# A change to a kernel

A Trainium2 kernel in raw Bass. Each change is traced through the code before it is run; then its result is given, and at the end why.

## The inputs

From the reference program:

~~~python
D_MODEL = 1024
BATCH = 1
SEQ = 256
DEPTH = 1
MEM_LEN = 256
MOBA_HEADS = D_MODEL // 128
MOBA_HEAD_DIM = 64
MOBA_WIDTH = MOBA_HEADS * MOBA_HEAD_DIM
MOBA_BLOCK = 256
MOBA_TOPK = 3
MOBA_Q_CHUNK = 32
GLA_HEADS = 4
GLA_VAL_DIM = (D_MODEL // 2) // GLA_HEADS
GLA_KEY_DIM = GLA_VAL_DIM // 2
GLA_K_WIDTH = GLA_HEADS * GLA_KEY_DIM
GLA_V_WIDTH = GLA_HEADS * GLA_VAL_DIM
GLA_GATE_RANK = 16
GLA_GATE_TEMP = 16.0
GLA_CHUNK = 64
MIX_WIDTH = MOBA_WIDTH + GLA_V_WIDTH
IN_SPLITS = (MOBA_WIDTH, MOBA_WIDTH, MOBA_WIDTH, GLA_K_WIDTH, GLA_K_WIDTH, GLA_V_WIDTH, GLA_V_WIDTH, GLA_GATE_RANK)
IN_WIDTH = 3 * MOBA_WIDTH + 2 * GLA_K_WIDTH + 2 * GLA_V_WIDTH + GLA_GATE_RANK
XATTN_HEADS = 4
XATTN_HEAD_DIM = D_MODEL // XATTN_HEADS
D_FF = 4 * D_MODEL
LN_EPS = 1e-5
RMS_EPS = 1e-6
DEEPNORM_ALPHA = (2.0 * DEPTH) ** 0.25
DEEPNORM_BETA = (8.0 * DEPTH) ** -0.25
kernel_name = "hymba_moba_gla_deepnorm_layer"
_drawn_inputs = setup_inputs
def setup_inputs(seed: int = 0) -> dict:
    key = jax.random.key(seed)
    ks = jax.random.split(key, 32)
    f32 = jnp.float32
    def nrm(k, shape, fan_in, gain=1.0):
        return jax.random.normal(k, shape, f32) * (gain * fan_in ** -0.5)
    L = DEPTH
    b = DEEPNORM_BETA
    in_gains = (1.0, 1.0, b, 1.0, 1.0, b, 1.0, 1.0)
    pieces = [nrm(ks[10 + i], (L, D_MODEL, w), D_MODEL, g) for i, (w, g) in enumerate(zip(IN_SPLITS, in_gains))]
    w_in = jnp.concatenate(pieces, axis=-1)
    xkv = jnp.concatenate([nrm(ks[20], (L, D_MODEL, D_MODEL), D_MODEL), nrm(ks[21], (L, D_MODEL, D_MODEL), D_MODEL, b)], axis=-1)
    return {
        "x": jax.random.normal(ks[0], (BATCH, SEQ, D_MODEL), f32),
        "mem": jax.random.normal(ks[1], (BATCH, MEM_LEN, D_MODEL), f32),
        "w_in": w_in,
        "w_gate_up": nrm(ks[2], (L, GLA_GATE_RANK, GLA_K_WIDTH), GLA_GATE_RANK),
        "b_gate": 0.1 * jax.random.normal(ks[3], (L, GLA_K_WIDTH), f32),
        "gla_norm_g": 1.0 + 0.02 * jax.random.normal(ks[4], (L, GLA_VAL_DIM), f32),
        "w_mix_o": nrm(ks[5], (L, MIX_WIDTH, D_MODEL), MIX_WIDTH, b),
        "ln1_g": 1.0 + 0.02 * jax.random.normal(ks[6], (L, D_MODEL), f32),
        "ln1_b": 0.02 * jax.random.normal(ks[7], (L, D_MODEL), f32),
        "w_xq": nrm(ks[8], (L, D_MODEL, D_MODEL), D_MODEL),
        "w_xkv": xkv,
        "w_xo": nrm(ks[9], (L, D_MODEL, D_MODEL), D_MODEL, b),
        "ln2_g": 1.0 + 0.02 * jax.random.normal(ks[22], (L, D_MODEL), f32),
        "ln2_b": 0.02 * jax.random.normal(ks[23], (L, D_MODEL), f32),
        "w_ff1": nrm(ks[24], (L, D_MODEL, D_FF), D_MODEL, b),
        "w_ff2": nrm(ks[25], (L, D_FF, D_MODEL), D_FF, b),
        "ln3_g": 1.0 + 0.02 * jax.random.normal(ks[26], (L, D_MODEL), f32),
        "ln3_b": 0.02 * jax.random.normal(ks[27], (L, D_MODEL), f32),
    }
def setup_inputs(seed=0):
    import zlib
    import numpy as np
    out = dict(_drawn_inputs(seed))
    spreads = {}
    factors = {'w_gate_up': 2.839,
     'b_gate': 7.089,
     'gla_norm_g': 25.296,
     'ln1_g': 2.716,
     'ln1_b': 2.861,
     'ln2_g': 7.664,
     'ln2_b': 7.863,
     'ln3_g': 7.821,
     'ln3_b': 8.73}
    for name, (base, spread) in spreads.items():
        noise = np.random.default_rng([zlib.crc32(name.encode()), seed]).standard_normal(out[name].shape)
        drawn = base * np.exp(spread * noise) if base else spread * noise
        out[name] = __import__('jax').numpy.asarray(drawn.astype(out[name].dtype))
    for name, factor in factors.items():
        out[name] = (out[name] * factor).astype(out[name].dtype)
    return out
~~~

## The kernel

This version passes the check below. Parts that the changes do not touch are left out, as marked.

~~~python
from contextlib import ExitStack
import numpy as np
import concourse.bass as bass
from concourse import mybir
D = 1024
S = 256
P = 128
HA, DA = 8, 64
HG, DK, DV = 4, 64, 128
CHUNK = 64
RANK = 16
HX, DX = 4, 256
# ... lines 13 to 15 left out
ALPHA = 2.0 ** 0.25
QA, KA, VA, QG, KG, VG, RG, GL = 0, 512, 1024, 1536, 1792, 2048, 2560, 3072
LEVELS = [64, 32, 16, 8, 4, 2, 1]
SLOPES = [2.0 ** (-8.0 * (h + 1) / HA) for h in range(HA)]
LN3_COLS = 704
# ... lines 21 to 27 stand in the diff
    c[:, C_ID:C_ID + P] = np.eye(P)
    q, k = np.arange(P)[:, None], np.arange(S)[None, :]
    c[:, C_DIST:C_DIST + P] = np.where(k[:, :P] <= q, k[:, :P] - q, MASKED)
    c[:, C_DIST + P:C_DIST + 3 * P] = np.where(k <= q + P, k - q - P, MASKED)
    s, t = np.arange(P)[:, None], np.arange(P)[None, :]
    for n, w in enumerate(LEVELS):
# ... lines 34 to 36 left out
CHUNKS = [
    ("w_in", "cols", QG), ("w_in", "cols", QA), ("w_in", "cols", KA), ("w_in", "cols", VA),
    ("w_in", "cols", VG), ("w_in", "cols", RG),
    ("w_xkv", "cols", 0), ("w_xkv", "cols", 512), ("w_xkv", "cols", 1024),
    ("w_mix_o", "rows", 0), ("w_mix_o", "rows", 512),
    ("w_xkv", "cols", 1536),
    ("w_xq", "cols", 0), ("w_xq", "cols", 512),
# ... lines 44 to 47 left out
C_LAST = C_LOOP + 2 * (G - 2)
MEM_CHUNK = 6
def unit(chunk, half):
    return 1 + 2 * chunk + half + (chunk >= MEM_CHUNK)
MEM_UNIT = unit(MEM_CHUNK, 0) - 1
# ... lines 53 to 58 stand in the diff
    return u + 1 - EARLY - sum(v <= u for v in POOL_UNITS)
def raw_count(u):
    return 16 * (u // RAW + (u % RAW >= EARLY))
FRONT_FILLS = (
    [("glr", 4), ("qg", 0), ("kg", 1), ("z", 5), ("qa0", 2), ("qa1", 3), ("ka0", 0), ("ka1", 1), ("va0", 2)]
# ... lines 64 to 75 left out
)
FILL = {}
for _name, _bank in FRONT_FILLS:
    FILL[_name] = (_bank, sum(b == _bank for b, _ in FILL.values()))
CHUNK_END = {0: "kg", 1: "qa1", 2: "ka1", 3: "va1", 4: "vg1", 5: "rg1", 6: "xk1", 7: "xk3", 8: "xv01",
# ... lines 81 to 87 stand in the diff
    weights = {"w_in": w_in, "w_xkv": w_xkv, "w_mix_o": w_mix_o, "w_xq": w_xq, "w_xo": w_xo}
    ln_rows = [(ln1_g, ln1_b), (ln2_g, ln2_b), (ln3_g, ln3_b)]
    ctx = ExitStack()
    with ctx:
        def sb(name, shape, dt=f32):
            return ctx.enter_context(nc.sbuf_tensor(name, shape, dt))
        def sem(name):
            return ctx.enter_context(nc.semaphore(name))
        raw = sb("raw", [P, RAW, 2048])
        w_hi = sb("w_hi", [P, 2, 2, 2048], f32r)
        w_lo = sb("w_lo", [P, 2, 2, 2048], f32r)
        actA_hi = sb("actA_hi", [P, 8, S], f32r)
        actA_lo = sb("actA_lo", [P, 8, S], f32r)
        actB_hi = sb("actB_hi", [P, 8, S], f32r)
# ... lines 102 to 109 stand in the diff
        negmax = sb("negmax", [P, 2 * HA])
        sums = sb("sums", [P, 2 * HA])
        rsums = sb("rsums", [P, 2 * HA])
        diag = sb("diag", [P, 8])
        ssq = sb("ssq", [P, 8])
        meansq = sb("meansq", [P, 8])
        rms = sb("rms", [P, 8])
        minus_half = sb("minus_half", [P, 8])
        stats = sb("stats", [P, 3, 2, 2, 6])
        mv = sb("mv", [P, 3, 2, 2])
        vareps = sb("vareps", [P, 3, 2, 1])
        rstd = sb("rstd", [P, 3, 2, 1])
        cmax = sb("cmax", [P, 2 * HX])
        cneg = sb("cneg", [P, 2 * HX])
        csum = sb("csum", [P, 2 * HX])
        crec = sb("crec", [P, 2 * HX])
        with ExitStack() as first:
            const = first.enter_context(nc.sbuf_tensor("const", [P, N_CONST], f32))
            probs = first.enter_context(nc.sbuf_tensor("probs", [P, HA * 384], f32))
            probsT = first.enter_context(nc.sbuf_tensor("probsT", [P, HA * 384], f32))
            qk = first.enter_context(nc.sbuf_tensor("qk", [P, 2048], f32))
# ... lines 131 to 135 left out
        again = sb("again", [P, N_CONST + 2 * HA * 384 + 2048 + 2048 + 2560 + 1536 + 512 + 512], f32r)
        at = dict(const=0, probs=N_CONST)
        at["probsT"] = at["probs"] + HA * 384
# ... lines 139 to 144 left out
        def shared(name, a, b):
            return again[:, at[name] + a:at[name] + b]
        ident = const[:, C_ID:C_ID + P]
        qaT = qk[:, 0:1024].rearrange("p (m s) -> p m s", m=4)
# ... lines 149 to 158 left out
        memkT = probs[:, 0:2048].rearrange("p (m s) -> p m s", m=8)
        lng = probs[:, 2048:3072]
# ... lines 161 to 163 left out
        mem_hi_pieces = [shared("att", 0, 512), shared("att", 512, 1024), shared("att", 1024, 1536),
                         shared("reset", 0, 512), shared("qkdiag", 0, 512), shared("gla", 2048, 2560),
                         shared("const", C_DIST, C_DIST + 512), shared("const", C_DIST + 512, C_DIST + 1024)]
        mem_pieces = [memkT[:, 2 * h:2 * h + 2, :].rearrange("p m s -> p (m s)") for h in range(HX)] \
            + [memv[:, m, c * 512:(c + 1) * 512] for c in range(2) for m in range(2)]
        mem_lo_pieces = [shared("probs", 512 * h, 512 * h + 512) for h in range(HX)] \
            + [shared("probsT", m * D + c * 512, m * D + (c + 1) * 512) for c in range(2) for m in range(2)]
        cq_hi, cq_lo = shared("values", 0, 2048).rearrange("p (m s) -> p m s", m=8), actB_lo
        cprobsT_hi = shared("gla", 0, 2048).rearrange("p (h m s) -> p h m s", h=HX, m=2)
        cprobsT_lo = actB_hi[:].rearrange("p (h m) s -> p h m s", h=HX)
# ... lines 174 to 179 stand in the diff
        bank_full = [sem(f"bank_full{b}") for b in range(8)]
        bank_free = [sem(f"bank_free{b}") for b in range(8)]
# ... lines 182 to 188 stand in the diff
        wglr_in, wgu_in, const_in, small_in, x_in = map(sem, ("wglr_in", "wgu_in", "const_in", "small_in", "x_in"))
        ln_in = [sem(f"ln_in{n}") for n in range(3)]
        out_done = sem("out_done")
        dve_link, act_link, pool_link = sem("dve_link"), sem("act_link"), sem("pool_link")
        zabs_done, softplus_done, cum_done = map(sem, ("zabs_done", "softplus_done", "cum_done"))
        reset_done, att_zeroed, headsel_done, half_done = map(sem, ("reset_done", "att_zeroed", "headsel_done", "half_done"))
        lev_q_zeroed = sem("lev_q_zeroed")
        bias_done, score_done, exp_done, prob_done = map(sem, ("bias_done", "score_done", "exp_done", "prob_done"))
        mix_hi = sem("mix_hi")
        expr_done, gate_done = sem("expr_done"), sem("gate_done")
        expo_done, decay_done, lev_done, qkdiag_done = map(sem, ("expo_done", "decay_done", "lev_done", "qkdiag_done"))
        ssq_done, meansq_done, rms_done, glao_done = map(sem, ("ssq_done", "meansq_done", "rms_done", "glao_done"))
        var_done, rstd_done, ln_done = map(sem, ("var_done", "rstd_done", "ln_done"))
        centred, rest_done = sem("centred"), sem("rest_done")
        yT_lo = sem("yT_lo")
        xT_hi = sem("xT_hi")
        cneg_done, cexp_done, cprob_done = map(sem, ("cneg_done", "cexp_done", "cprob_done"))
        mem_hi, mem_lo = sem("mem_hi"), sem("mem_lo")
        cq_hi_done, cT_hi_done = sem("cq_hi_done"), sem("cT_hi_done")
        cross_hi = sem("cross_hi")
        sq_done, hid_hi, hid_lo = map(sem, ("sq_done", "hid_hi", "hid_lo"))
        def wait_full(eng, name):
            b, before = FILL[name]
            eng.wait_ge(bank_full[b], before + 1)
            return bank[b]
        def freed(name):
            return bank_free[FILL[name][0]]
# ... lines 216 to 224 stand in the diff
                eng.wait_ge(lo_done, lo_count(u))
        def early(act_part, w_part):
            return [act_part[:].rearrange("p a s -> p (a s)"), w_part[:, 0, 0, :], w_part[:, 0, 1, :]]
        def half_view(u):
            return raw[:, u % RAW, :]
        block = ctx.enter_context(nc.Block())
        @block.sync
        def _(sp):
            def chunk_source(c, half):
                name, kind, at = CHUNKS[c]
                w = weights[name]
                if kind == "cols":
                    return w[half * 512:(half + 1) * 512, at:at + 512].rearrange("(a p) n -> p a n", p=P)
                return w[at + half * 256:at + (half + 1) * 256, :].rearrange("(a p) n -> p a n", p=P)
# ... lines 239 to 246 stand in the diff
                    load(unit(c, half), chunk_source(c, half), 4 if CHUNKS[c][1] == "cols" else 2)
            def load_ln(n):
# ... lines 249 to 260 stand in the diff
                load_chunk(c)
            load(MEM_UNIT, memT.rearrange("(a p) s -> p a s", p=P), 8)
            load_chunk(6)
            sp.dma_start(X[:], x.rearrange("(t p) n -> p t n", p=P)).then_inc(x_in, 16)
            load_chunk(7)
# ... lines 266 to 268 left out
            sp.wait_ge(bank_full[FILL["pv1"][0]], FILL["pv1"][1] + 1)
# ... lines 270 to 273 left out
            def load_ff1(u, g):
                sp.dma_start(raw[:, u % RAW, :].rearrange("p (a n) -> p a n", a=4),
                             ff1_src[u % 2][:, :, bass.ds(g * 512, 512)]).then_inc(raw_in[u % RAW], 16)
            def load_ff2(u, g):
                sp.dma_start(raw[:, u % RAW, :].rearrange("p (a n) -> p a n", a=2),
                             w_ff2[bass.ds(g * 512 + (u % 2) * 256, 256), :].rearrange("(a p) n -> p a n", p=P))\
                    .then_inc(raw_in[u % RAW], 16)
            for c, source, g in ((C_FF1_0, load_ff1, 0), (C_FF1_1, load_ff1, 1), (C_FF2_0, load_ff2, 0)):
                for half in range(2):
                    u = unit(c, half)
                    wait_lo(sp, u - RAW)
                    source(u, g)
                if c == C_FF1_0:
                    sp.wait_ge(ln_done, 4)
                    load_ln(1)
            u0 = unit(C_LOOP, 0)
            with sp.Fori(0, G // 2 - 1) as i:
                for n in range(4):
                    for half in range(2):
                        k = 2 * n + half
                        sp.wait_ge(lo_done, i * 8 + lo_count(u0 + k - RAW))
# ... lines 295 to 298 left out
            for half in range(2):
                u = unit(C_LAST, half)
                wait_lo(sp, u - RAW)
                load_ff2(u, G - 1)
            sp.wait_ge(ln_done, 8)
            load_ln(2)
            for t in range(2):
                half = (LN3_COLS, D)[t] // 2
                for n in range(2):
                    sp.wait_ge(ln_done, 8 + 2 * t + n + 1)
                    cols = slice(n * half, (n + 1) * half)
                    sp.dma_start(out[t * P:(t + 1) * P, cols], X[:, t, cols]).then_inc(out_done, 16)
                if t == 0:
                    sp.wait_ge(rest_done, 1)
                    sp.dma_start(out[0:P, LN3_COLS:], X[:, 0, LN3_COLS:]).then_inc(out_done, 16)
            sp.wait_ge(out_done, 80)
        @block.gpsimd
        def _(pool):
# ... lines 317 to 319 left out
            pool.memset(reset[:, :].rearrange("p (c s) -> p c s", s=CHUNK)[:, :, 0:1], 0.0).then_inc(reset_done, 1)
            pool.memset(headsel[:], 0.0).then_inc(pool_link, 1)
            pool.wait_ge(pool_link, 2)
            pool.memset(headsel[0:64, 0:1], 1.0).then_inc(headsel_done, 1)
# ... lines 324 to 329 stand in the diff
                                   SLOPES[h] * DA ** 0.5, None, ALU.mult).then_inc(bias_done, 1)
            wait_out(pool, "qg")
            wait_out(pool, "kg")
            pool.tensor_tensor(qkdiag[:], qgT, kgT, ALU.mult).then_inc(qkdiag_done, 1)
# ... lines 334 to 345 left out
            for n in range(len(LEVELS) + 1):
# ... lines 347 to 352 left out
                if n >= 2:
                    b, before = FILL[f"lv{n - 2}"]
                    pool.wait_ge(bank_full[b], before + 1)
                if n < 2:
                    pool.wait_ge(bank_full[FILL["score7"][0]], FILL["score7"][1] + 1)
# ... lines 358 to 374 left out
            for n in range(3):
# ... lines 376 to 380 left out
                for t in range(2):
# ... lines 382 to 384 left out
                    if n == 1:
                        wait_out(pool, f"yt{t}1")
                        pool.wait_ge(xT_hi, 2 * t + 6)
                        sl = (slice(None), slice(4, 8), slice(t * P, (t + 1) * P))
                        pool.tensor_tensor(actA_lo[sl], yT_half[t], actA_hi[sl].bitcast(f32), ALU.subtract)\
                            .then_inc(yT_lo, 1)
                    if n == 2 and t == 0:
                        v, rest = X[:, t, LN3_COLS:], slice(LN3_COLS, D)
                        pool.wait_ge(ln_in[2], 32)
                        pool.wait_ge(rstd_done, 5)
                        pool.tensor_scalar(v, v, mv[:, n, t, 0:1], rstd[:, n, t, :], ALU.subtract, ALU.mult)\
# ... lines 396 to 401 left out
        def _(act):
            def hi(u, dst, chunk=None):
                act.wait_ge(raw_in[u % RAW], raw_count(u))
                if chunk is not None and chunk >= 2:
# ... lines 406 to 410 left out
                    else:
                        act.wait_ge(bank_full[3], FF_BASE[3] + 1)
                act.copy(dst, half_view(u)).then_inc(hi_done, 1)
            def hi_half(c, half):
                hi(unit(c, half), w_hi[:, c % 2, half, :], c)
            def evacuate(name, dst, scale=None):
                b = wait_full(act, name)
# ... lines 418 to 447 stand in the diff
            def exps(h):
                for t, (a, b) in enumerate(((0, P), (P, 3 * P))):
                    if t == 0:
                        act.wait_ge(score_done, h + 1)
                    else:
                        wait_out(act, f"score{h}")
                    v = probs[:, h * 384 + a:h * 384 + b]
                    act.activation(v, v, ACT.Exp, bias=negmax[:, 2 * h + t:2 * h + t + 1], scale=-1.0,
                                   accum_out=sums[:, 2 * h + t:2 * h + t + 1]).then_inc(exp_done, 1)
            def transposed(h):
                b = wait_full(act, f"pt{h}")
                act.copy(probsT[:, h * 384:(h + 1) * 384], b[:, 0:384]).then_inc(freed(f"pt{h}"), 1)
            hi_half(4, 0)
            evacuate("va0", va[:, 0, :])
            exps(0)
            exps(1)
            hi_half(4, 1)
            exps(2)
            exps(3)
            evacuate("va1", va[:, 1, :])
            hi_half(5, 0)
            evacuate("vg0", vg[:, 0, :])
            exps(4)
            exps(5)
            hi_half(5, 1)
            exps(6)
            exps(7)
            evacuate("vg1", vg[:, 1, :])
# ... lines 476 to 478 left out
            hi_half(6, 0)
# ... lines 480 to 487 left out
            def mix(n, name):
                b = wait_full(act, name)
                if name.startswith("pv"):
                    dst = actA_hi[:, 2 * n:2 * n + 2, :]
                else:
                    dst = actA_hi[:, 4:8, (n - 2) * P:(n - 1) * P]
                act.copy(dst, b[:, :].rearrange("p (m s) -> p m s", m=dst.shape[1])).then_inc(mix_hi, 1)
# ... lines 495 to 497 left out
            act.copy(diag[:], b[:, 0:8]).then_inc(freed("diag"), 1)
# ... lines 499 to 521 left out
            for r in range(2):
                b = wait_full(act, f"off{r}")
                act.copy(attoff.rearrange("p (f r) s -> p f r s", r=2)[:, :, r, :],
                         b[:, 0:S].rearrange("p (f s) -> p f s", f=2)).then_inc(freed(f"off{r}"), 1)
# ... lines 526 to 538 left out
            def piece(k, name=None):
                if name is None:
                    wait_full(act, "av1")
                    wait_out(act, "lv6")
                    src = mem_pieces[k]
                else:
                    src = wait_full(act, name)[:, :]
                act.copy(mem_hi_pieces[k], src).then_inc(mem_hi, 1)
# ... lines 547 to 561 left out
            def cq(h):
                b = wait_full(act, f"xq{h}")
                act.copy(cq_hi[:, 2 * h:2 * h + 2, :].rearrange("p m s -> p (m s)"), b[:, :]).then_inc(cq_hi_done, 1)
            def cexps(h):
                act.wait_ge(cneg_done, h + 1)
                b = wait_full(act, f"cs{h}")
                for t in range(2):
# ... lines 569 to 571 left out
                    i.then_inc(cexp_done if t == 0 else freed(f"cs{h}"), 1)
            def cT(h):
                b = wait_full(act, f"cpt{h}")
                act.copy(cprobsT_hi[:, h, :, :].rearrange("p m s -> p (m s)"), b[:, :]).then_inc(cT_hi_done, 1)
            def cross(h):
                b = wait_full(act, f"cpv{h}")
                act.copy(actB_hi[:, 2 * h:2 * h + 2, :], b[:, :].rearrange("p (m s) -> p m s", m=2)).then_inc(cross_hi, 1)
# ... lines 579 to 602 left out
            def relus(g2, f, use):
                b = 2 * g2 + f
                act.wait_ge(bank_full[b], use)
                act.activation(relu[:, f, :], bank[b][:, :], ACT.Relu).then_inc(bank_free[b], 1)
# ... lines 607 to 610 left out
            def hi_loop(k, half, i):
                u = unit(C_LOOP + k, half)
                act.wait_ge(raw_in[u % RAW], i * 32 + raw_count(u))
                if k % 2:
                    act.wait_ge(rows_used, i * 2 + (3 + k // 2))
                else:
                    act.wait_ge(bank_full[k - 1], i + (FF_BASE[k - 1] + k // 2))
                act.copy(w_hi[:, (C_LOOP + k) % 2, half, :], raw[:, u % RAW, :]).then_inc(hi_done, 1)
            def first_relu(t):
                wait_full(act, f"hid{t}")
                act.activation(relu[:, t, :], bank[FILL[f"hid{t}"][0]][:, :], ACT.Relu).then_inc(freed(f"hid{t}"), 1)
# ... lines 622 to 635 left out
            hi_half(C_FF2_0, 0)
# ... lines 637 to 639 left out
            hi_half(C_FF2_0, 1)
            hid(1, 0, 3)
            relus(1, 1, FF_BASE[3] + 1)
            hi_half(C_LOOP, 0)
            hid(1, 1, 4)
            hi_half(C_LOOP, 1)
# ... lines 646 to 659 left out
        def _(dve):
# ... lines 661 to 663 left out
                ins.then_inc(dve_link, 1)
                dve.wait_ge(dve_link, chain[0])
            def lo(u, dst, hi_part):
                dve.wait_ge(hi_done, hi_count(u))
                dve.tensor_tensor(dst, half_view(u), hi_part.bitcast(f32), ALU.subtract).then_inc(lo_done, 1)
# ... lines 669 to 682 stand in the diff
                i = dve.tensor_scalar(zlin[:, f * S:(f + 1) * S], b[:, f * S:(f + 1) * S], bgate[:, f:f + 1], None, ALU.add)
                i.then_inc(freed("z") if f == 1 else dve_link, 1)
            chain[0] += 1
# ... lines 686 to 697 stand in the diff
                b = wait_full(dve, f"score{h}")
                dve.wait_ge(bias_done, h + 1)
                for t, (a, e) in enumerate(((0, P), (P, 3 * P))):
                    i = dve.tensor_tensor_reduce(
                        out=probs[:, h * 384 + a:h * 384 + e], in0=b[:, a:e],
                        in1=probsT[:, h * 384 + a:h * 384 + e], scale=-DA ** -0.5, scalar=3e38,
                        op0=ALU.add, op1=ALU.min, accum_out=negmax[:, 2 * h + t:2 * h + t + 1])
                    i.then_inc(score_done if t == 0 else freed(f"score{h}"), 1)
            def norm(h):
                dve.wait_ge(exp_done, 2 * h + 2)
                link(dve.reciprocal(rsums[:, 2 * h:2 * h + 2], sums[:, 2 * h:2 * h + 2]))
                for t, (a, e) in enumerate(((0, P), (P, 3 * P))):
                    v = probs[:, h * 384 + a:h * 384 + e]
                    dve.tensor_scalar(v, v, rsums[:, 2 * h + t:2 * h + t + 1], None, ALU.mult).then_inc(prob_done, 1)
            lo_half(4, 0)
# ... lines 713 to 716 left out
            lo_half(4, 1)
            norm(2)
            norm(3)
            lo_half(5, 0)
# ... lines 721 to 724 left out
            lo_half(5, 1)
            norm(6)
            norm(7)
            def exponents(n):
# ... lines 729 to 731 left out
                else:
                    dve.wait_ge(bank_full[FILL["score7"][0]], FILL["score7"][1] + 1)
                if n < len(LEVELS) and LEVELS[n] < CHUNK:
# ... lines 735 to 739 left out
                    dve.tensor_tensor(ev[:, :, 1, :], cv[:, :, 1, :], mid, ALU.subtract).then_inc(expo_done, 1)
# ... lines 741 to 756 left out
            def masked(n):
# ... lines 758 to 763 left out
                dve.copy_predicated(
# ... lines 765 to 767 left out
                    b[:, :].rearrange("p (a b w) -> p a b w", a=8, w=w)).then_inc(freed(name), 1)
            def silu(t):
# ... lines 770 to 774 left out
                dve.tensor_tensor(v, v, b[:, :], ALU.mult).then_inc(freed(f"rg{t}"), 1)
            def mix(n, name):
# ... lines 777 to 780 left out
                hi_part = actA_hi[sl]
                dve.tensor_tensor(actA_lo[sl], b[:, :].rearrange("p (m s) -> p m s", m=hi_part.shape[1]),
                                  hi_part.bitcast(f32), ALU.subtract).then_inc(freed(name), 1)
# ... lines 784 to 813 left out
            dve.wait_ge(bank_full[b1[0]], b1[1] + 1)
            for t in range(2):
                b = bank[FILL[f"av{t}"][0]]
                for h in range(HG):
# ... lines 818 to 820 left out
                    i.then_inc(dve_link if h < HG - 1 else freed(f"av{t}"), 1)
# ... lines 822 to 840 left out
            def add_half(n, t, c, banks):
                b, full, free = banks[c]
                v = X[:, t, c * 512:(c + 1) * 512]
                dve.wait_ge(full[0], full[1])
                dve.scalar_tensor_tensor(v, v, ALPHA, b[:, :], ALU.mult, ALU.add).then_inc(free, 1)
            def half_stats(n, t, c, banks):
                b, full, free = banks[c]
                dve.wait_ge(free, full[1])
                dve.bn_stats(stats[:, n, t, c, :], X[:, t, c * 512:(c + 1) * 512]).then_inc(dve_link, 1)
                chain[0] += 1
            def normalize(n, t):
# ... lines 852 to 857 left out
                for c in cols:
                    dve.scalar_tensor_tensor(X[:, t, c], X[:, t, c], mv[:, n, t, 0:1], lng[:, c],
                                             ALU.subtract, ALU.mult).then_inc(dve_link, 1)
# ... lines 861 to 875 left out
            def xpose(n, name):
# ... lines 877 to 880 left out
                dve.tensor_tensor(actA_lo[sl], b[:, :].rearrange("p (m s) -> p m s", m=4),
                                  actA_hi[sl].bitcast(f32), ALU.subtract).then_inc(freed(name), 1)
# ... lines 883 to 890 left out
            def piece(k, name=None):
                src = mem_pieces[k] if name is None else wait_full(dve, name)[:, :]
                dve.wait_ge(mem_hi, k + 1)
                dve.tensor_tensor(mem_lo_pieces[k], src, mem_hi_pieces[k].bitcast(f32), ALU.subtract)\
                    .then_inc(mem_lo if name is None else freed(name), 1)
            def cq(h):
# ... lines 897 to 899 left out
                dve.tensor_tensor(cq_lo[sl], b[:, :].rearrange("p (m s) -> p m s", m=2),
                                  cq_hi[sl].bitcast(f32), ALU.subtract).then_inc(freed(f"xq{h}"), 1)
            def cT(h):
                b = wait_full(dve, f"cpt{h}")
                dve.wait_ge(cT_hi_done, h + 1)
                dve.tensor_tensor(cprobsT_lo[:, h], b[:, :].rearrange("p (m s) -> p m s", m=2),
                                  cprobsT_hi[:, h].bitcast(f32), ALU.subtract).then_inc(freed(f"cpt{h}"), 1)
# ... lines 907 to 922 left out
            def cross(h):
                b = wait_full(dve, f"cpv{h}")
                dve.wait_ge(cross_hi, h + 1)
                dve.tensor_tensor(actB_lo[:, 2 * h:2 * h + 2, :], b[:, :].rearrange("p (m s) -> p m s", m=2),
                                  actB_hi[:, 2 * h:2 * h + 2, :].bitcast(f32), ALU.subtract)\
                    .then_inc(freed(f"cpv{h}"), 1)
# ... lines 929 to 961 left out
            def hid(g2, f, n):
                dve.wait_ge(hid_hi, n)
                sl = (slice(None), slice(4 * g2 + 2 * f, 4 * g2 + 2 * f + 2), slice(None))
                dve.tensor_tensor(actB_lo[sl], relu[:, f, :].rearrange("p (m s) -> p m s", m=2),
                                  actB_hi[sl].bitcast(f32), ALU.subtract).then_inc(hid_lo, 1)
            def lo_loop(k, half, i):
# ... lines 968 to 970 left out
                dve.tensor_tensor(w_lo[:, c % 2, half, :], raw[:, u % RAW, :], w_hi[:, c % 2, half, :].bitcast(f32),
                                  ALU.subtract).then_inc(lo_done, 1)
# ... lines 973 to 975 left out
            def first_hid(t):
                b = wait_full(dve, f"ht{t}")
                dve.wait_ge(hid_hi, t + 1)
                dve.tensor_tensor(actB_lo[:, 0:4, t * P:(t + 1) * P], b[:, :].rearrange("p (m s) -> p m s", m=4),
                                  actB_hi[:, 0:4, t * P:(t + 1) * P].bitcast(f32), ALU.subtract)\
                    .then_inc(freed(f"ht{t}"), 1)
# ... lines 982 to 1018 left out
        def _(pe):
            def begin(name):
                b, before = FILL[name]
                if before:
                    pe.wait_ge(bank_free[b], before)
                return bank[b]
            def full(name):
                return bank_full[FILL[name][0]]
# ... lines 1027 to 1030 left out
            def weight(c, k, a, b):
                return [w[:, c % 2, k // 4, (k % 4) * 512 + a:(k % 4) * 512 + b] for w in (w_hi, w_lo)]
            def weight_rows(c, k, a, b):
                return [w[:, c % 2, k // 2, (k % 2) * 1024 + a:(k % 2) * 1024 + b] for w in (w_hi, w_lo)]
            A, B = (actA_hi, actA_lo), (actB_hi, actB_lo)
            def features(c, step, src, name, ready=None):
                b = begin(name)
                for m in range(2):
                    for k in range(8):
                        if step == 0 and m == 0 and k % 4 == 0:
                            wait_lo(pe, unit(c, k // 4))
                            if ready is not None:
                                ready(k // 4)
                        i = three(b[:, m * S:(m + 1) * S], weight(c, k, (2 * step + m) * P, (2 * step + m + 1) * P),
                                  [a[:, k, :] for a in src], k == 0, k == 7)
                i.then_inc(full(name), 1)
            def tokens(c, t, src, name, between={}):
                b = begin(name)
                for k in range(8):
# ... lines 1050 to 1053 left out
                    i = three(b[:, :], [a[:, k, t * P:(t + 1) * P] for a in src], weight(c, k, 0, 512), k == 0, k == 7)
                i.then_inc(full(name), 1)
            def rows(c, part, src, names, base, between={}):
                for t in range(2):
                    for n in range(2):
                        b = begin(names[2 * t + n]) if part == 0 else bank[FILL[names[2 * t + n]][0]]
                        for k in range(4):
# ... lines 1061 to 1064 left out
                            i = three(b[:, :], [a[:, base + k, t * P:(t + 1) * P] for a in src],
                                      weight_rows(c, k, n * 512, (n + 1) * 512), part == 0 and k == 0,
                                      part == 1 and k == 3)
                        if part == 1:
                            i.then_inc(full(names[2 * t + n]), 1)
                        elif t == 1 and n == 1:
                            i.then_inc(rows_used, 1)
# ... lines 1072 to 1105 stand in the diff
            def score(h):
                b = begin(f"score{h}")
                r = slice(64 * (h % 2), 64 * (h % 2) + 64)
                pe.matmul(b[:, 0:P], qaT[r, h // 2, 0:P], kaT[r, h // 2, 0:P], start=True, stop=True)
                pe.matmul(b[:, P:3 * P], qaT[r, h // 2, P:S], kaT[r, h // 2, :], start=True, stop=True)\
                    .then_inc(full(f"score{h}"), 1)
            def transpose_probs(h):
                b = begin(f"pt{h}")
                pe.wait_ge(prob_done, 2 * h + 2)
                for a in range(3):
                    i = pe.transpose(b[:, a * P:(a + 1) * P], probs[:, h * 384 + a * P:h * 384 + (a + 1) * P], ident)
                i.then_inc(full(f"pt{h}"), 1)
            tokens(3, 0, A, "va0")
            for name in ("qa0", "qa1", "ka0", "ka1"):
# ... lines 1120 to 1122 left out
            tokens(3, 1, A, "va1")
            tokens(4, 0, A, "vg0")
            for h in range(4, 8):
                score(h)
            tokens(4, 1, A, "vg1")
            for h in range(4):
                transpose_probs(h)
            tokens(5, 0, A, "rg0")
            for h in range(4, 8):
                transpose_probs(h)
            tokens(5, 1, A, "rg1")
            for name in ["va0", "va1"] + [f"pt{h}" for h in range(HA)]:
                wait_out(pe, name)
            for n in range(2):
                b = begin(f"pv{n}")
# ... lines 1138 to 1144 left out
                i.then_inc(full(f"pv{n}"), 1)
# ... lines 1146 to 1153 left out
            i.then_inc(full("diag"), 1)
            def level(n):
# ... lines 1156 to 1161 left out
                i.then_inc(full(f"lv{n}"), 1)
# ... lines 1163 to 1176 left out
            banks = [begin("off0"), begin("off1")]
            for f in range(2):
                for r in range(2):
                    v = lev[1][64 * r:64 * r + 64, f * S:(f + 1) * S]
                    i = pe.matmul(banks[r][:, f * P:(f + 1) * P], v[:, 0:P], v[:, P:S], start=True, stop=True)
                    if f == 1:
                        i.then_inc(full(f"off{r}"), 1)
# ... lines 1184 to 1186 left out
            for t in range(2):
# ... lines 1188 to 1193 left out
                i.then_inc(full(f"av{t}"), 1)
# ... lines 1195 to 1197 left out
            def transpose_gla():
                for t in range(2):
# ... lines 1200 to 1203 left out
                    i.then_inc(full(f"gt{t}"), 1)
# ... lines 1205 to 1208 left out
            def transpose_x(n, t, name, halves=(0, 1)):
                for c in halves:
# ... lines 1211 to 1214 left out
                    i.then_inc(full(f"{name}{t}{c}"), 1)
# ... lines 1216 to 1220 left out
            def cscore(h):
# ... lines 1222 to 1228 left out
                i.then_inc(full(f"cs{h}"), 1)
            def ctranspose(h):
# ... lines 1231 to 1235 left out
                i.then_inc(full(f"cpt{h}"), 1)
            def cvalues(h):
# ... lines 1238 to 1245 left out
                i.then_inc(full(f"cpv{h}"), 1)
# ... lines 1247 to 1277 left out
            tokens(C_FF1_0, 0, A, "hid0", between={4: lambda: pe.wait_ge(yT_lo, 1), 6: lambda: transpose_x(1, 1, "yt")})
            wait_out(pe, "yt10")
            tokens(C_FF1_0, 1, A, "hid1", between={4: lambda: pe.wait_ge(yT_lo, 2)})
            def transpose_hidden():
                for t in range(2):
# ... lines 1283 to 1286 left out
                    i.then_inc(full(f"ht{t}"), 1)
            def ff1(g2, par, lo_need, free_need, between=None):
                for f in range(2):
                    b = bank[2 * g2 + f]
                    pe.wait_ge(bank_free[2 * g2 + f], free_need[f])
                    for m in range(2):
                        for k in range(8):
                            if f == 0 and m == 0 and k % 4 == 0:
                                pe.wait_ge(lo_done, lo_need[k // 4])
                            i = three(b[:, m * S:(m + 1) * S],
                                      [w[:, par, k // 4, (k % 4) * 512 + (2 * f + m) * P:(k % 4) * 512 + (2 * f + m + 1) * P]
                                       for w in (w_hi, w_lo)], [a[:, k, :] for a in A], k == 0, k == 7)
                    i.then_inc(bank_full[2 * g2 + f], 1)
                    if f == 0 and between is not None:
                        between()
            def ff2(g2, par, lo_need, hid_need=None, first=False, last=False):
                if not first:
                    pe.wait_ge(hid_lo, hid_need)
                for t in range(2):
                    for n in range(2):
                        b = bank[4 + 2 * t + n]
                        if first:
                            pe.wait_ge(bank_free[4 + 2 * t + n], FF_BASE[4 + 2 * t + n])
                        for k in range(4):
                            if t == 0 and n == 0 and k % 2 == 0:
                                pe.wait_ge(lo_done, lo_need[k // 2])
                            i = three(b[:, :], [a[:, 4 * g2 + k, t * P:(t + 1) * P] for a in B],
                                      [w[:, par, k // 2, (k % 2) * 1024 + n * 512:(k % 2) * 1024 + (n + 1) * 512]
                                       for w in (w_hi, w_lo)], first and k == 0, last and k == 3)
                        if last:
                            i.then_inc(bank_full[4 + 2 * t + n], 1)
# ... lines 1318 to 1326 left out
                    ff1(g, c % 2, [i * 8 + n for n in need(c)],
                        [i + (FF_BASE[2 * g + f] + g) for f in range(2)])
                    ff2(1 - g, (c + 1) % 2, [i * 8 + n for n in need(c + 1)], i * 4 + (2 + 2 * g))
            ff2(1, C_LAST % 2, need(C_LAST), 2 * G - 2, last=True)
# ... lines 1331 to 1341 stand in the diff
    args = {n: nc.dram_tensor(f"in_{n}", arrays[f"in_{n}"].shape, mybir.dt.float32, kind="ExternalInput").ap()
            for n in names + ["consts"]}
    out = nc.dram_tensor("out", (S, D), mybir.dt.float32, kind="ExternalOutput").ap()
    build(nc, out=out, **args)
    result = run_bass_kernel_spmd(nc, [arrays], core_ids=[0]).results[0]["out"]
    return result.reshape(1, S, D)
~~~

## The check

Each version is built for the chip and then run in the instruction-level simulator with its race detector on. The run must end, and the outputs must be finite and agree with the reference within bounds. A version can fail by a data race, a semaphore race, a deadlock, NaN or inf, wrong values, a read of memory that it has not written, or a refusal by the build. The simulator fills memory that was never written with NaN and refuses most reads of bytes that still belong to an earlier tile. The race detector takes semaphore waits and drains, with what follows from them, as order. Queue order serves between TensorE's matmuls and transposes, except in the row-tile case below; on another engine it does not order a compute instruction's write after an earlier compute instruction's read, whatever the distance. It also counts as data races, when nothing orders them, two engines on one PSUM bank and 32-partition quadrant, reads included; two matmuls from different row tiles of one tiling mode into one bank and quadrant; and two Pool instructions in which different Q7 cores both read or both write the same 16 partitions, the cores being counted from each operand's start partition. A wait on an engine's compute instruction covers its earlier compute instructions. Most reads of SBUF or PSUM bytes last written under another tensor's name are refused, padding included.

## Change 1, to the kernel above

~~~diff
--- before.py
+++ after.py
@@ -21,7 +21,7 @@
 MASKED = -1e36
 C_ID, C_DIST, C_MASK = 0, P, P + 3 * P
 N_CONST = C_MASK + len(LEVELS) * P
-WARM_UP = 2
+WARM_UP = 3
 G = 8
 def shape_constants():
     c = np.zeros((P, N_CONST), np.float32)
@@ -53,6 +53,14 @@
 RAW = 4
 POOL_UNITS = [unit(12, 1), unit(C_FF1_0, 1)]
 EARLY = 3
+EARLY_CUTS = []
+for _p in range(4):
+    EARLY_CUTS.append((0, 2 * _p, 512 * _p, 512 * _p + 512))
+    for _a in range(2 if _p == 0 else 1):
+        _n = 512 if _p == 0 else 1024
+        EARLY_CUTS.append((1 + _p // 2, 2 * _p + 1, 1024 * (_p % 2) + _n * _a, 1024 * (_p % 2) + _n * _a + _n))
+def early_count(u, column):
+    return 1 + [(cut[0], cut[3]) for cut in EARLY_CUTS].index((u, column))
 def hi_count(u):
     return u + 1 - EARLY
 def lo_count(u):
@@ -81,7 +89,7 @@
              10: "mo11", 11: "xv11", 12: "xq1", 13: "xq3", 15: "xo11", C_FF1_0: "hid1"}
 ROWS_END = {9: 1, 14: 2, C_FF2_0: 3}
 FF_BASE = [sum(b == bank for b, _ in FILL.values()) for bank in range(8)]
-def build(nc, x, xT, memT, w_in, w_gate_up, b_gate, gla_norm_g, w_mix_o, ln1_g, ln1_b, w_xq, w_xkv,
+def build(nc, x, xT, memT, w_in, w_glr, w_gate_up, b_gate, gla_norm_g, w_mix_o, ln1_g, ln1_b, w_xq, w_xkv,
           w_xo, ln2_g, ln2_b, w_ff1, w_ff2, ln3_g, ln3_b, consts, out):
     f32, f32r, i32 = mybir.dt.float32, mybir.dt.float32r, mybir.dt.int32
     ALU, ACT, AX = mybir.AluOpType, mybir.ActivationFunctionType, mybir.AxisListType
@@ -102,8 +110,8 @@
         actB_lo = sb("actB_lo", [P, 8, S], f32r)
         X = sb("X", [P, 2, D])
         wglr = sb("wglr", [P, 8, RANK])
-        wgu = sb("wgu", [RANK, 256])
-        glrT = sb("glrT", [RANK, S])
+        wgu = sb("wgu", [2 * RANK, 256])
+        glrT = sb("glrT", [2 * RANK, S])
         bgate = sb("bgate", [P, 2])
         headsel = sb("headsel", [P, 2])
         gnorm = sb("gnorm", [P, DV])
@@ -174,6 +182,7 @@
         yT_half = [qk[:, t * 512:(t + 1) * 512].rearrange("p (m s) -> p m s", m=4) for t in range(2)]
         relu = att[:, 0:1024].rearrange("p (b n) -> p b n", b=2)
         lev_q = [v[:, :].rearrange("p (a r s) -> p a r s", a=4, r=2) for v in (reset, qkdiag)]
+        wglr_split = shared("probs", 0, 1024).rearrange("p (k n) -> p k n", k=8)
         def level_mask(n):
             return const[:, C_MASK + n * P:C_MASK + (n + 1) * P].bitcast(i32)
         bank = [ctx.enter_context(nc.psum_tensor(f"bank{b}", [P, 512], f32)) for b in range(8)]
@@ -182,7 +191,8 @@
         raw_in = [sem(f"raw_in{r}") for r in range(RAW)]
         hi_done = sem("hi_done")
         lo_done = sem("lo_done")
-        early_in = [sem(f"early_in{n}") for n in range(2 * EARLY)]
+        early_in = [sem(f"early_in{n}") for n in range(8)]
+        wglr_zeroed, wglr_hi, wglr_lo = map(sem, ("wglr_zeroed", "wglr_hi", "wglr_lo"))
         early_hi, early_lo = sem("early_hi"), sem("early_lo")
         pool_lo = sem("pool_lo")
         rows_used = sem("rows_used")
@@ -216,9 +226,9 @@
         def wait_out(eng, name):
             b, before = FILL[name]
             eng.wait_ge(bank_free[b], before + 1)
-        def wait_lo(eng, u, piece=1):
+        def wait_lo(eng, u):
             if u < EARLY:
-                eng.wait_ge(early_lo, 2 * u + piece + 1)
+                eng.wait_ge(early_lo, early_count(u, 2048))
             elif u in POOL_UNITS:
                 eng.wait_ge(pool_lo, POOL_UNITS.index(u) + 1)
             else:
@@ -239,8 +249,6 @@
             def load(u, src, tiles):
                 if u >= RAW:
                     wait_lo(sp, u - RAW)
-                if u == RAW:
-                    sp.wait_ge(bank_full[FILL["glr"][0]], 1)
                 sp.dma_start(half_view(u).rearrange("p (a n) -> p a n", a=tiles), src).then_inc(raw_in[u % RAW], 16)
             def load_chunk(c):
                 for half in range(2):
@@ -249,12 +257,11 @@
                 g, b = ln_rows[n]
                 sp.dma_start(lng, g.partition_broadcast(P)).then_inc(ln_in[n], 16)
                 sp.dma_start(lnb, b.partition_broadcast(P)).then_inc(ln_in[n], 16)
-            for u in range(EARLY):
-                src = xT.rearrange("(a p) s -> p a s", p=P) if u == 0 else chunk_source(0, u - 1)
-                tiles = src.shape[1] // 2
-                for piece in range(2):
-                    sp.dma_start(raw[:, u, piece * 1024:(piece + 1) * 1024].rearrange("p (a n) -> p a n", a=tiles),
-                                 src[:, piece * tiles:(piece + 1) * tiles, :]).then_inc(early_in[2 * u + piece], 16)
+            for p in range(4):
+                sp.dma_start(raw[:, 0, 512 * p:512 * p + 512].rearrange("p (a s) -> p a s", a=2),
+                             xT.rearrange("(a p) s -> p a s", p=P)[:, 2 * p:2 * p + 2, :]).then_inc(early_in[2 * p], 16)
+                sp.dma_start(raw[:, 1 + p // 2, 1024 * (p % 2):1024 * (p % 2) + 1024].rearrange("p (a n) -> p a n", a=2),
+                             chunk_source(0, p // 2)[:, 2 * (p % 2):2 * (p % 2) + 2, :]).then_inc(early_in[2 * p + 1], 16)
             load_chunk(1)
             sp.dma_start(const[:], consts).then_inc(const_in, 16)
             for c in range(2, 6):
@@ -324,6 +331,7 @@
             pool.wait_ge(headsel_done, 1)
             pool.memset(headsel[64:128, 1:2], 1.0).then_inc(headsel_done, 1)
             pool.wait_ge(headsel_done, 2)
+            pool.memset(wglr_split.bitcast(f32), 0.0).then_inc(wglr_zeroed, 1)
             pool.wait_ge(const_in, 16)
             for h in range(HA):
                 pool.tensor_scalar(probsT[:, h * 384:(h + 1) * 384], const[:, C_DIST:C_DIST + 384],
@@ -418,30 +426,34 @@
                 if scale is None:
                     return act.copy(dst, b[:, :]).then_inc(freed(name), 1)
                 return act.mul(dst, b[:, :], scale).then_inc(freed(name), 1)
-            act.dma_start(wglr[:], w_in[:, GL:GL + RANK].rearrange("(a p) n -> p a n", p=P)).then_inc(wglr_in, 16)
+            act.dma_start(wglr[:].rearrange("p a n -> p (a n)"), w_glr).then_inc(wglr_in, 16)
             act.wait_ge(half_done, 1)
             act.copy(diag[:], minus_half[:])
-            act.dma_start(wgu[:], w_gate_up).then_inc(wgu_in, 16)
+            for n in range(2):
+                act.dma_start(wgu[n * RANK:(n + 1) * RANK, :], w_gate_up).then_inc(wgu_in, 16)
             act.dma_start(bgate[:], b_gate).then_inc(small_in, 16)
             act.dma_start(gnorm[:], gla_norm_g.partition_broadcast(P)).then_inc(small_in, 16)
-            for u, whole in enumerate(early(actA_hi, w_hi)):
-                for piece in range(2):
-                    act.wait_ge(early_in[2 * u + piece], 16)
-                    act.copy(whole[:, piece * 1024:(piece + 1) * 1024], raw[:, u, piece * 1024:(piece + 1) * 1024])\
-                        .then_inc(early_hi, 1)
+            first_hi = early(actA_hi, w_hi)
+            for u, dma, a, b in EARLY_CUTS:
+                act.wait_ge(early_in[dma], 16)
+                act.copy(first_hi[u][:, a:b], raw[:, u, a:b]).then_inc(early_hi, 1)
+            act.wait_ge(wglr_in, 16)
+            act.wait_ge(wglr_zeroed, 1)
+            act.copy(wglr_split[:, :, 0:RANK], wglr[:]).then_inc(wglr_hi, 1)
             hi_half(1, 0)
-            wait_full(act, "glr")
-            act.copy(glrT[:], bank[4][0:RANK, 0:S]).then_inc(freed("glr"), 1)
             hi_half(1, 1)
             evacuate("qg", qgT, DK ** -0.5)
             evacuate("kg", kgT)
+            wait_full(act, "glr")
+            act.copy(glrT[:], bank[4][0:2 * RANK, 0:S]).then_inc(freed("glr"), 1)
+            hi_half(2, 0)
+            evacuate("qa0", qaT[:, 0:2, :].rearrange("p m s -> p (m s)"))
             act.wait_ge(zabs_done, 1)
             act.activation(zabs, zabs, ACT.Exp, scale=-1.0).then_inc(act_link, 1)
             act.wait_ge(act_link, 1)
             act.activation(zabs, zabs, ACT.Ln, bias=1.0).then_inc(softplus_done, 1)
-            for n in range(2):
-                hi_half(2, n)
-                evacuate(f"qa{n}", qaT[:, 2 * n:2 * n + 2, :].rearrange("p m s -> p (m s)"))
+            hi_half(2, 1)
+            evacuate("qa1", qaT[:, 2:4, :].rearrange("p m s -> p (m s)"))
             for n in range(2):
                 hi_half(3, n)
                 evacuate(f"ka{n}", kaT[:, 2 * n:2 * n + 2, :].rearrange("p m s -> p (m s)"))
@@ -669,14 +681,17 @@
             def lo_half(c, half):
                 lo(unit(c, half), w_lo[:, c % 2, half, :], w_hi[:, c % 2, half, :])
             flat = "p a s -> p (a s)"
-            for u, (whole, hi_part) in enumerate(zip(early(actA_lo, w_lo), early(actA_hi, w_hi))):
-                for piece in range(2):
-                    cut = slice(piece * 1024, (piece + 1) * 1024)
-                    dve.wait_ge(early_hi, 2 * u + piece + 1)
-                    dve.tensor_tensor(whole[:, cut], raw[:, u, cut], hi_part[:, cut].bitcast(f32), ALU.subtract)\
-                        .then_inc(early_lo, 1)
+            first_hi, first_lo = early(actA_hi, w_hi), early(actA_lo, w_lo)
+            for n, (u, _, a, b) in enumerate(EARLY_CUTS):
+                dve.wait_ge(early_hi, n + 1)
+                dve.tensor_tensor(first_lo[u][:, a:b], raw[:, u, a:b], first_hi[u][:, a:b].bitcast(f32), ALU.subtract)\
+                    .then_inc(early_lo, 1)
+            dve.wait_ge(wglr_hi, 1)
+            dve.tensor_tensor(wglr_split[:, :, RANK:2 * RANK], wglr[:], wglr_split[:, :, 0:RANK].bitcast(f32),
+                              ALU.subtract).then_inc(wglr_lo, 1)
             lo_half(1, 0)
             lo_half(1, 1)
+            lo_half(2, 0)
             dve.wait_ge(small_in, 32)
             b = wait_full(dve, "z")
             for f in range(2):
@@ -686,12 +701,11 @@
             dve.wait_ge(dve_link, chain[0])
             wait_out(dve, "z")
             dve.scalar_tensor_tensor(zabs, zlin, -1.0, zlin, ALU.mult, ALU.max).then_inc(zabs_done, 1)
-            lo_half(2, 0)
-            lo_half(2, 1)
             dve.wait_ge(softplus_done, 1)
             link(dve.scalar_tensor_tensor(zlin, zlin, 0.0, zabs, ALU.min, ALU.subtract))
             dve.wait_ge(reset_done, 1)
             dve.tensor_tensor_scan(cum, reset[:], zlin, 0.0, ALU.mult, ALU.add).then_inc(cum_done, 1)
+            lo_half(2, 1)
             lo_half(3, 0)
             lo_half(3, 1)
             def score(h):
@@ -1072,34 +1086,39 @@
             pe.wait_ge(reset_done, 1)
             for _ in range(WARM_UP):
                 pe.matmul(bank[7][:, :], reset[:, 0:P], reset[:, :], start=True, stop=True)
+            banks = [begin("qg"), begin("kg")]
+            for k in range(8):
+                unit_w, end = 1 + k // 4, 512 * (k % 4) + 512
+                if k >= 2:
+                    end = 1024 * (k % 4 // 2) + 1024
+                if k < 2 or k % 2 == 0:
+                    pe.wait_ge(early_lo, early_count(0, 512 * (k // 2) + 512))
+                    pe.wait_ge(early_hi, early_count(unit_w, end))
+                stat = [weight(0, k, m * P, (m + 1) * P) for m in range(4)]
+                dst = [banks[m // 2][:, (m % 2) * S:(m % 2 + 1) * S] for m in range(4)]
+                for m in range(4):
+                    pe.matmul(dst[m], stat[m][0], actA_hi[:, k, :], start=k == 0 and m % 2 == 0, stop=False,
+                              skip_group_check=True)
+                    pe.matmul(dst[m], stat[m][0], actA_lo[:, k, :], start=False, stop=False, skip_group_check=True)
+                if k < 2 or k % 2 == 0:
+                    pe.wait_ge(early_lo, early_count(unit_w, end))
+                for m in range(4):
+                    i = pe.matmul(dst[m], stat[m][1], actA_hi[:, k, :], start=False, stop=k == 7, skip_group_check=True)
+                    if k == 7 and m % 2 == 1:
+                        i.then_inc(full(("qg", "kg")[m // 2]), 1)
             b = begin("glr")
-            pe.wait_ge(wglr_in, 16)
+            pe.wait_ge(wglr_lo, 1)
             for k in range(8):
-                if k % 4 == 0:
-                    pe.wait_ge(early_in[k // 4], 16)
-                i = pe.matmul(b[0:RANK, 0:S], wglr[:, k, :], raw[:, 0, k * S:(k + 1) * S], start=k == 0, stop=k == 7)
+                pe.matmul(b[:, 0:S], wglr_split[:, k, :], actA_hi[:, k, :], start=k == 0, stop=False)
+                i = pe.matmul(b[:, 0:S], wglr_split[:, k, :], actA_lo[:, k, :], start=False, stop=k == 7)
             i.then_inc(full("glr"), 1)
-            banks = [begin("qg"), begin("kg")]
-            for piece in range(4):
-                if piece % 2 == 0:
-                    wait_lo(pe, 0, piece // 2)
-                wait_lo(pe, 1 + piece // 2, piece % 2)
-                for m in range(4):
-                    dst = banks[m // 2][:, (m % 2) * S:(m % 2 + 1) * S]
-                    for k in range(2 * piece, 2 * piece + 2):
-                        stat, mov = weight(0, k, m * P, (m + 1) * P), (actA_hi[:, k, :], actA_lo[:, k, :])
-                        pe.matmul(dst, stat[0], mov[0], start=k == 0 and m % 2 == 0, stop=False, skip_group_check=True)
-                        pe.matmul(dst, stat[0], mov[1], start=False, stop=False, skip_group_check=True)
-                        i = pe.matmul(dst, stat[1], mov[0], start=False, stop=k == 7, skip_group_check=True)
-                    if piece == 3 and m % 2 == 1:
-                        i.then_inc(full(("qg", "kg")[m // 2]), 1)
+            features(1, 0, A, "qa0")
             b = begin("z")
             wait_out(pe, "glr")
-            pe.wait_ge(wgu_in, 16)
+            pe.wait_ge(wgu_in, 32)
             for f in range(2):
                 i = pe.matmul(b[:, f * S:(f + 1) * S], wgu[:, f * P:(f + 1) * P], glrT[:], start=True, stop=True)
             i.then_inc(full("z"), 1)
-            features(1, 0, A, "qa0")
             features(1, 1, A, "qa1")
             features(2, 0, A, "ka0")
             features(2, 1, A, "ka1")
@@ -1331,11 +1350,12 @@
 def kernel(**inputs):
     import concourse.bacc as bacc
     from concourse.bass_utils import run_bass_kernel_spmd
-    names = ["x", "xT", "memT", "w_in", "w_gate_up", "b_gate", "gla_norm_g", "w_mix_o", "ln1_g", "ln1_b",
+    names = ["x", "xT", "memT", "w_in", "w_glr", "w_gate_up", "b_gate", "gla_norm_g", "w_mix_o", "ln1_g", "ln1_b",
              "w_xq", "w_xkv", "w_xo", "ln2_g", "ln2_b", "w_ff1", "w_ff2", "ln3_g", "ln3_b"]
     laid = {n: np.asarray(a)[0] for n, a in inputs.items()}
     laid["b_gate"] = laid["b_gate"].reshape(2, P).T
     laid["xT"], laid["memT"] = laid["x"].T, laid["mem"].T
+    laid["w_glr"] = laid["w_in"][:, GL:GL + RANK].reshape(8, P, RANK).transpose(1, 0, 2).reshape(P, 8 * RANK)
     arrays = {f"in_{n}": np.ascontiguousarray(laid[n]) for n in names}
     arrays["in_consts"] = shape_constants()
     nc = bacc.Bacc("TRN2", target_bir_lowering=False, num_devices=1)
~~~

### Trace

1. Hunks in order.
- `WARM_UP` 2→3: one more matmul into `bank[7]`.
- `EARLY_CUTS`, `early_count`: a new cut list for units 0..2 of `raw`.
- `build` gains `w_glr`; `wgu` and `glrT` grow to 32 partitions.
- `wglr_split`: f32r view `shared("probs", 0, 1024)` as [128, 8, 128], under the name `again`.
- `early_in` has 8 semaphores; new `wglr_zeroed`, `wglr_hi`, `wglr_lo`.
- `wait_lo` uses `early_count(u, 2048)`; SP loses its wait on `bank_full[glr]`; eight early DMAs.
- Pool: memset of `wglr_split`.
- ACT: `wglr` load, two `wgu` DMAs, early copies, hi copy into `wglr_split`, `glr` evacuation moved, Exp/Ln moved after `qa0`.
- DVE: early subtracts, lo part of `wglr_split`, `lo_half(2, *)` moved.
- PE: qg/kg loop first, then `glr` from the split (bank 4), `qa0` before `z`, `wgu_in` 32.
- Host: `w_glr` laid out [128, 128].

2. The cut list as (unit, dma, a, b): 1 (0,0,0,512); 2 (1,1,0,512); 3 (1,1,512,1024); 4 (0,2,512,1024); 5 (1,3,1024,2048); 6 (0,4,1024,1536); 7 (2,5,0,1024); 8 (0,6,1536,2048); 9 (2,7,1024,2048). The DMAs agree: p=1 writes `raw[:,0,512:1024]` on `early_in[2]` and `raw[:,1,1024:2048]` on `early_in[3]`; p=3 writes `raw[:,2,1024:2048]` on `early_in[7]`. Each semaphore has one DMA. `early_count(u, 2048)` is 8, 5, 9 for u = 0, 1, 2, the last DVE read of each slot, so SP's reloads are covered. ACT's read precedes through `dve.wait_ge(early_hi, n + 1)`.

3. The removed SP wait guarded PE's read of `raw[:, 0]` for `glr`. The new `glr` matmuls read `actA_hi`/`actA_lo` instead, so that reader is gone.

4. PE waits in the k loop. k=0: `early_lo` 1, `early_hi` 2, then `early_lo` 2. k=1: `early_lo` 1 (x columns 256:512 lie in cut 1), `early_hi` 3, `early_lo` 3. k=2: end 2048, `early_lo` 4, `early_hi` 5, `early_lo` 5, also covering k=3. k=4: unit 2, end 1024, waits 6, 7, 7. k=6: 8, 9, 9. Every operand lies inside a waited cut. `start=k == 0 and m % 2 == 0`: m=0 starts bank 0, m=1 overwrites cleared columns 256:512, m=2 starts bank 1; no later start occurs. The Trainium skill, PSUM — Partial Sum Buffer, names this idiom as working for disjoint columns.

5. `glr` values. Stationary columns 0:16 hold hi, 16:32 lo, the rest zero. Output rows 0:16 are hi·x and rows 16:32 lo·x; `wgu` holds `w_gate_up` twice, so the K=32 matmul sums both. `wgu_in` 32 needs both DMAs in full. The host layout gives `w_glr[p, a*16+n] = w_in[a*128+p, GL+n]`, matching the old view. The `wglr_split` writers are ordered: memset → `wglr_zeroed` → ACT copy → `wglr_hi` → DVE subtract → `wglr_lo` → PE. DVE's read of `wglr` follows `wglr_in` through ACT. All three writes use the name `again`, the name PE reads.

6. Is the memset legal? It writes `wglr_split.bitcast(f32)`, and an f32r matmul later consumes columns 32:128 from it. The other f32r producers printed write the f32r view itself. Whether the build demands an f32r producer, the Trainium skill does not say; this stays an open refusal risk.

7. Aliasing of `probs[:, 0:1024]`. `again` overlays `const`, `probs` and the rest, with `at["probs"] = N_CONST`. The next printed writer is DVE's `score(h)`, after `wait_full(dve, f"score{h}")`. The score matmuls come later on PE than `glr`, and the Trainium skill, TensorE: Matmul & The Clock Gate, states that matmuls end in program order, so PE's reads are done. DVE's own lo write is ordered through `wglr_lo` → PE → score full. `score(h)` writes all 384 columns of each head under `probs` before `exps` reads them. Pool's next instruction writes `probsT`, which begins at `at["probs"] + HA * 384`, disjoint bytes, all operands from partition 0.

8. Deadlock? ACT order: early copies, wglr hi, `hi_half(1,0)`, `hi_half(1,1)`, evacuate qg, kg, glr, `hi_half(2,0)`, evacuate qa0, wait `zabs_done`, Exp, Ln, `hi_half(2,1)`, qa1. DVE: early, wglr lo, lo(1,0), lo(1,1), lo(2,0), wait z, zabs, wait `softplus_done`, scan, lo(2,1). PE: qg/kg, glr, qa0, z, qa1, ka0.
- Units: (1,0)=3, (1,1)=4, (2,0)=5, (2,1)=6. Unit 5's load needs `early_lo` 5. `hi_half(2,0)` waits on the chunk two back; `CHUNK_END[0]` is "kg", though lines 406 to 410 are left out. kg fills first, so it proceeds.
- lo(2,0) needs `hi_done` 3, given before the zabs wait. z needs `wait_out(pe, "glr")`, given earlier on ACT, and qa0 needs lo units 3 and 4. z fills, DVE makes zabs, ACT makes softplus.
- lo(2,1) needs `hi_done` 4 after Ln; ka0 waits for it, and nothing before it on ACT needs ka0. The chain closes without a cycle. `hi_done` and `lo_done` keep their unit order, so the counts stand.

9. Bank conflicts. ACT reads bank 4 after `wait_full(act, "glr")`, while PE writes bank 2 (qa0); z uses bank 5. The fill order per bank is unchanged: bank 0 qg then ka0, bank 1 kg then ka1, bank 2 qa0 then va0. The `glr` output now covers 128 partitions of bank 4; the next fill waits on `bank_free[4]`, raised by ACT's copy.

10. Overwrite of `w_hi[:, 0]` and `w_lo[:, 0]` by chunk 2. ACT has passed `wait_full(act, "kg")` in `evacuate("kg")` before `hi_half(2,0)`, and that increment sits on the last matmul of the k loop (k=7, m=3). DVE's lo(2,0) follows `hi_done` 3 and inherits the order. The `glr` matmuls do not read chunk 0's weights.

11. Same-engine neighbours on DVE. `zlin`, `zabs` and `cum` are defined in omitted lines. The removed position of `lo_half(2, *)` lay between the zabs instruction, which reads `zlin`, and the in-place write of `zlin`. That write waits `softplus_done`, which follows ACT's `zabs_done` wait, so the read is ordered before it. On ACT, Exp→Ln keeps `act_link` 1. The `qaT` evacuations write `qk`, with `scale` None, and raise `freed` as before. If `zlin` or `zabs` lay inside `probs[:, 0:1024]`, they would still follow z full, after the `glr` reads; their lines are not printed.

12. Raw slot reads by the `hi` path: `raw_count(3)` = 16 on slot 3, `raw_count(4)` = 16 on slot 0, unchanged by the cuts. SBUF use per partition is the same, since `wgu` and `glrT` keep their row bytes. Three semaphores plus two `early_in` are added.

13. Weighing. No race, cycle or wrong index follows from the printed lines. The riskiest new access is PE's read of `wglr_split` over the bytes of `probs`; it is closed before by `pe.wait_ge(wglr_lo, 1)` with the chain from `wglr_zeroed`, and after by `wait_full(dve, f"score{h}")`. The leftover risk is a build refusal of the f32-typed memset feeding an f32r matmul (step 6). The forecast is a pass.

Verdict before the run: it passes the check (chance of passing: 66 in 100).

### Result

The version passed the check. It also gave the right result on a Trainium2 chip.

## Why change 1 passed

A near version read memory that it had not written, or went out of bounds:

~~~text
RuntimeError: Attempt to read data for sbuf tensor again (id: 45) accessed memory that's potentially conflicting with
  - probs (line 136, 
~~~

From that version to this one:

~~~diff
--- before.py
+++ after.py
@@ -332,5 +332,5 @@
             pool.memset(headsel[64:128, 1:2], 1.0).then_inc(headsel_done, 1)
             pool.wait_ge(headsel_done, 2)
-            pool.memset(probs[:, 0:1024], 0.0).then_inc(wglr_zeroed, 1)
+            pool.memset(wglr_split.bitcast(f32), 0.0).then_inc(wglr_zeroed, 1)
             pool.wait_ge(const_in, 16)
             for h in range(HA):
~~~

The most fragile place is `wglr_split`, a view of `again` laid over the bytes of `probs`. The `glr` matmuls read all 128 columns of `wglr_split[:, k, :]`, but ACT writes only `0:RANK` and DVE only `RANK:2 * RANK`. Columns 32:128 of each of the 8 blocks, 96 columns, have the Pool memset as their only writer before PE reads them.

The deciding rule comes from the check's statement: most reads of SBUF or PSUM bytes last written under another tensor's name are refused, padding included. `pool.memset(wglr_split.bitcast(f32), 0.0)` writes under `again`, the name PE reads, and the chain `wglr_zeroed` → `wglr_hi` → `wglr_lo` orders it before the matmuls.

The near version zeroed the same bytes with `pool.memset(probs[:, 0:1024], 0.0)`. Waits and values were identical; only the name differed. Its message names both tensors: a read of `again` "potentially conflicting with" `probs`. It names no instruction; the reader is likely the first `glr` matmul, whose stationary operand holds those 96 columns.

The same zeros reach the same addresses in both versions, so the near version would likely be harmless on a chip (not run). This version's correctness on the chip rests on the chip run, not on the simulator pass.

The trace in hindsight. Step 5 decided it: "All three writes use the name `again`, the name PE reads", with the chain from `wglr_zeroed` to `wglr_lo`.

The result settles step 6: the build accepts the f32-typed memset feeding an f32r matmul. It also settles the absence of a cycle in step 8.

Step 8 rested in part on the left-out waits inside `hi`, step 7 on the left-out calls of DVE's `score`, and step 11 on the unprinted definitions of `zlin`, `zabs` and `cum`. Step 13 stressed ordering as the protection; the near version shows the name of the memset's target mattered as much.

To carry over. When a change reads a new view laid over another tensor's bytes, list who last writes every column of the operand, zero padding included, and check that each write goes through the tensor name that the reader uses.
